# A change to a kernel

A Trainium2 kernel in Tile. Each change is traced through the code before it is run; then its result is given, and at the end why.

## The inputs

From the reference program:

~~~python
D_MODEL = 1024
BATCH = 1
SEQ = 1024
DEPTH = 1
DEC_BATCH = 8
DEC_SEQ = 16
PAST_LEN = 512
CHUNK = 64
LEFT_CHUNKS = 8
BAND = LEFT_CHUNKS * CHUNK
N_HEADS = 16
HEAD_DIM = 64
ATTN_WIDTH = N_HEADS * HEAD_DIM
ATTN_SCALE = HEAD_DIM ** -0.5
MAX_REL = 128
LRU_WIDTH = 1024
LRU_BLOCKS = 16
LRU_BLOCK = LRU_WIDTH // LRU_BLOCKS
CONV_W = 4
LRU_C = 8.0
PEER_HEADS = 8
N_KEYS = 128
N_EXPERTS = N_KEYS * N_KEYS
D_KEY = 256
HALF_KEY = D_KEY // 2
TOPK_HALF = 16
TOPK = 16
TOKEN_BLOCK = 128
EPS = 1e-6
NEG_INF = -1e30
IN_COLS = 3 * ATTN_WIDTH + 2 * LRU_WIDTH + 2 * D_MODEL
SPLITS = (ATTN_WIDTH, 2 * ATTN_WIDTH, 3 * ATTN_WIDTH, 3 * ATTN_WIDTH + LRU_WIDTH,
          3 * ATTN_WIDTH + 2 * LRU_WIDTH, 3 * ATTN_WIDTH + 2 * LRU_WIDTH + D_MODEL)
kernel_name = 'hybrid_stream_band_rglru_peer'
~~~

The reference program's inputs, by name, type and shape:

~~~text
x_prompt: float32 [1, 1024, 1024]
x_sample: float32 [8, 16, 1024]
cache_k: float32 [1, 8, 512, 16, 64]
cache_v: float32 [1, 8, 512, 16, 64]
state_conv: float32 [1, 8, 3, 1024]
state_lru: float32 [1, 8, 1024]
norm_mix: float32 [1, 1024]
w_in: float32 [1, 1024, 7168]
rel_table: float32 [1, 16, 257]
conv_w: float32 [1, 4, 1024]
conv_b: float32 [1, 1024]
lru_wr: float32 [1, 16, 64, 64]
lru_br: float32 [1, 1024]
lru_wi: float32 [1, 16, 64, 64]
lru_bi: float32 [1, 1024]
lru_lambda: float32 [1, 1024]
w_branch_attn: float32 [1, 1024, 1024]
w_branch_lru: float32 [1, 1024, 1024]
w_out: float32 [1, 1024, 1024]
norm_ffn: float32 [1, 1024]
peer_wq: float32 [1, 1024, 2048]
peer_keys1: float32 [1, 8, 128, 128]
peer_keys2: float32 [1, 8, 128, 128]
peer_u: float32 [1, 16384, 1024]
peer_v: float32 [1, 16384, 1024]
norm_final: float32 [1024]
~~~

## The kernel

This version passes the check below. Parts that the changes do not touch are left out, as marked.

~~~python
from collections import deque
from contextlib import ExitStack
import numpy as np
import concourse.bass as bass
import concourse.tile as tile
from concourse import mybir
from concourse._compat import with_exitstack
F32 = mybir.dt.float32
U32 = mybir.dt.uint32
I32 = mybir.dt.int32
U16 = mybir.dt.uint16
F32R = mybir.dt.float32r
F16 = mybir.dt.float16
BF16 = mybir.dt.bfloat16
ACTF = mybir.ActivationFunctionType
ALU = mybir.AluOpType
AX = mybir.AxisListType
D = 1024
KT = 8
NPB = 8
SB = 8
NB = 9
TT = NB * 128
NH = 16
EPS = 1e-6
NEG = -1e30
LOW = -3e38
GELU_A = 0.044715
# ... lines 29 to 41 stand in the diff
@with_exitstack
def kernel_body(ctx, tc, a):
    nc = tc.nc
# ... lines 45 to 51 stand in the diff
    sm_p = ctx.enter_context(tc.tile_pool(name="sm", bufs=4))
    dr_p = ctx.enter_context(tc.tile_pool(name="dr", bufs=1, space=bass.MemoryType.DRAM))
    ps_p = ctx.enter_context(tc.tile_pool(name="ps_p", bufs=2, space=bass.MemoryType.PSUM))
# ... lines 55 to 63 stand in the diff
    nc.sync.dma_start(far_s, a["far_s"])
    iota = const.tile([128, 128], F16, name="iota")
    P.iota(iota, pattern=[[1, 128]], base=0, channel_multiplier=0, allow_small_or_imprecise_dtypes=True)
    xr_last = const.tile([128, 8, 3], F32, name="xr_last")
    h_last = const.tile([128, 8], F32, name="h_last")
    V.memset(xr_last, 0.0)
    V.memset(h_last, 0.0)
    st_conv = const.tile([128, 8, 8, 3], F32, name="st_conv")
    nc.sync.dma_start(st_conv, a["st_conv"])
    st_lru = const.tile([128, 8, 8], F32, name="st_lru")
    nc.sync.dma_start(st_lru, a["st_lru"])
    conv_s = const.tile([128, 8, 8, 3], F32, name="conv_s")
    lru_s = const.tile([128, 8, 8], F32, name="lru_s")
    hb = const.tile([128, 2, 8], F32, name="hb")
    V.tensor_scalar(hb, par[:, B_R:B_I + 1, :], 0.5, None, op0=ALU.mult)
    sp = const.tile([128, 8], F32, name="sp")
    t0 = const.tile([128, 8], F32, name="sp0")
    t1 = const.tile([128, 8], F32, name="sp1")
    t2 = const.tile([128, 8], F32, name="sp2")
    lam = par[:, LAM, :]
    V.tensor_scalar(t0, lam, -1.0, None, op0=ALU.mult)
    V.tensor_tensor(t1, lam, t0, op=ALU.min)
    S.activation(t1, t1, ACTF.Exp)
    V.tensor_scalar(t2, t1, 2.0, None, op0=ALU.add)
    V.reciprocal(t2, t2)
    V.tensor_tensor(t1, t1, t2, op=ALU.mult)
    V.tensor_tensor(t2, t1, t1, op=ALU.mult)
    V.memset(sp, 1.0 / 17.0)
    for n in (15, 13, 11, 9, 7, 5, 3, 1):
        V.tensor_tensor(sp, sp, t2, op=ALU.mult)
        V.tensor_scalar(sp, sp, 1.0 / n, None, op0=ALU.add)
    V.scalar_tensor_tensor(sp, t1, 2.0, sp, op0=ALU.mult, op1=ALU.mult)
    V.scalar_tensor_tensor(sp, t0, 0.0, sp, op0=ALU.max, op1=ALU.add)
    sp4 = const.tile([128, 8], F32, name="sp4")
    V.tensor_scalar(sp4, sp, 4.0, None, op0=ALU.mult)
    sp4n = const.tile([128, 8], F32, name="sp4n")
    V.tensor_scalar(sp4n, sp, -4.0, None, op0=ALU.mult)
    xt_d = {b: dr_p.tile([128, D], F32, name=f"xt_d{b}") for b in range(NB)}
    s_d = {b: dr_p.tile([8, 128, 2, 128], F32, name=f"s_d{b}") for b in range(NB)}
    e_d = {b: dr_p.tile([128, 128], I32, name=f"e_d{b}") for b in GATHER}
# ... lines 104 to 113 stand in the diff
        V.tensor_tensor(q, r, r, op=ALU.mult)
        V.tensor_tensor(q, q, m, op=ALU.mult)
        V.tensor_scalar(q, q, -0.5, 1.5, op0=ALU.mult, op1=ALU.add)
        V.tensor_tensor(r, r, q, op=ALU.mult)
        return r
    def ssq(x, junk, q_=""):
        ss = sm_p.tile([128, 1], F32, name="ss" + q_)
        S.activation(junk, x, ACTF.Square, accum_out=ss)
        return ss
    def split(hi, lo, src, eng):
# ... lines 124 to 129 stand in the diff
        if hi is None:
# ... lines 131 to 137 stand in the diff
        T.matmul(out, r32(lh), r32(rh), start=first, stop=False)
        T.matmul(out, r32(lh), r32(rl), start=False, stop=False)
        T.matmul(out, r32(ll), r32(rh), start=False, stop=last)
    def proj(src, x, Tn):
        hi, lo = load_split(src)
        ps = ps_p.tile([128, Tn], F32, name="pp", tag="pp")
        for k in range(KT):
            mm3(ps, (hi[:, k, :], lo[:, k, :]), (x[:, 0, k, 0:Tn], x[:, 1, k, 0:Tn]), k == 0, k == KT - 1)
        return ps
    def transpose_in(x, dst, c0):
        pt = ps_s.tile([128, 8, 128], F32, name="tr", tag="S")
        for k in range(8):
            T.transpose(pt[:, k, :], x[:, k * 128:(k + 1) * 128], ident)
        split(dst[:, 0, :, c0:c0 + 128], dst[:, 1, :, c0:c0 + 128], pt, V)
    fill = deque()
    def tick(n=1):
# ... lines 154 to 160 stand in the diff
        Tp = len(pb) * 128
        samp = SB in blocks
        due = [0.0]
        def scr(shape, name, dt=F32):
            return mp["s"].tile(shape, dt, name=name, tag="s")
        def pair(name):
            return mp["big"].tile([128, 2, KT, Tn], F32, name=name, tag="big")
        def pj(src, x):
            ps = proj(src, x, Tn)
            due[0] += rate
            while due[0] >= 1.0:
                due[0] -= 1.0
                tick()
            return ps
        xn = pair("xn")
        gain = w_p.tile([128, D], F32, name="gain", tag="raw", bufs=RAW_BUFS)
        nc.sync.dma_start(gain, a["norm_mix"].to_broadcast([128, D]))
        for i, b in enumerate(blocks):
            x = w_p.tile([128, D], F32, name="x", tag="hi")
            nc.sync.dma_start(x, a["x"][b])
            xs = w_p.tile([128, D], F32, name="xs", tag="lo")
            r = rstd_of(ssq(x, xs))
            V.scalar_tensor_tensor(xs, x, r, gain, op0=ALU.mult, op1=ALU.mult)
            transpose_in(xs, xn, i * 128)
        ol = pair("ol")
        def lru_in(c):
            ps = pj(a["w_in"][CX + c], xn)
            bd = mp["b"].tile([128, 2, 128], F32, name="bd")
            nc.sync.dma_start(bd, a["lru_bd"][c])
            xr = scr([128, 3 + Tn], "xr")
            xc = scr([128, Tn], "xc")
            V.tensor_copy(xr[:, 0:3], xr_last[:, c, :])
            S.copy(xr[:, 3:3 + Tp], ps[:, 0:Tp])
            if samp:
                xq = sm_p.tile([128, 8, 19], F32, name="xq", bufs=1)
                V.tensor_copy(xq[:, :, 0:3], st_conv[:, c])
                S.copy(xq[:, :, 3:19], ps[:, Tp:Tn].rearrange("p (s t) -> p s t", s=8))
            V.tensor_copy(xr_last[:, c, :], xr[:, Tp:Tp + 3])
            V.tensor_scalar(xc[:, 0:Tp], xr[:, 0:Tp], par[:, CW0, c:c + 1], par[:, C_B, c:c + 1],
                            op0=ALU.mult, op1=ALU.add)
            for i in range(1, 4):
                V.scalar_tensor_tensor(xc[:, 0:Tp], xr[:, i:i + Tp], par[:, CW0 + i, c:c + 1], xc[:, 0:Tp],
                                       op0=ALU.mult, op1=ALU.add)
            if samp:
                V.tensor_copy(conv_s[:, c], xq[:, :, 16:19])
                xcs = xc[:, Tp:Tn].rearrange("p (s t) -> p s t", s=8)
                V.tensor_scalar(xcs, xq[:, :, 0:16], par[:, CW0, c:c + 1], par[:, C_B, c:c + 1],
                                op0=ALU.mult, op1=ALU.add)
                for i in range(1, 4):
                    V.scalar_tensor_tensor(xcs, xq[:, :, i:i + 16], par[:, CW0 + i, c:c + 1], xcs,
                                           op0=ALU.mult, op1=ALU.add)
            return bd, xc
# ... lines 213 to 223 left out
        def lru_gates(c, bd, xc, gb):
            pr = ps_p.tile([128, Tn], F32, name="pp", tag="pp")
            T.matmul(pr, bd[:, 0, :], xc, start=True, stop=True)
            tr = scr([128, Tn], "tr")
            S.activation(tr, pr, ACTF.Tanh, scale=0.5, bias=hb[:, 0, c:c + 1])
            pi = ps_p.tile([128, Tn], F32, name="pp", tag="pp")
            T.matmul(pi, bd[:, 1, :], xc, start=True, stop=True)
            ti = scr([128, Tn], "ti")
            S.activation(ti, pi, ACTF.Tanh, scale=0.5, bias=hb[:, 1, c:c + 1])
            av = scr([128, Tn], "av")
            S.activation(av, tr, ACTF.Exp, scale=sp4n[:, c:c + 1], bias=sp4n[:, c:c + 1])
            S.activation(tr, tr, ACTF.Tanh, scale=sp4[:, c:c + 1], bias=sp4[:, c:c + 1])
            V.scalar_tensor_tensor(xc, ti, 1.0, xc, op0=ALU.add, op1=ALU.mult)
            S.activation(ti, av, ACTF.Square)
            V.scalar_tensor_tensor(tr, ti, 1.0, tr, op0=ALU.add, op1=ALU.mult)
            S.activation(tr, tr, ACTF.Sqrt)
            V.scalar_tensor_tensor(xc, xc, 0.5, tr, op0=ALU.mult, op1=ALU.mult)
            h = ti
            V.tensor_tensor_scan(h[:, 0:Tp], av[:, 0:Tp], xc[:, 0:Tp], h_last[:, c:c + 1],
                                 op0=ALU.mult, op1=ALU.add)
            V.tensor_copy(h_last[:, c:c + 1], h[:, Tp - 1:Tp])
            if samp:
                bs = xc[:, Tp:Tn].rearrange("p (s t) -> p s t", s=8)[:, :, 0:1]
                as_ = av[:, Tp:Tn].rearrange("p (s t) -> p s t", s=8)[:, :, 0:1]
                ah = sm_p.tile([128, 8, 1], F32, name="ah")
                V.tensor_tensor(ah, as_, st_lru[:, c].unsqueeze(2), op=ALU.mult)
                V.tensor_tensor(bs, bs, ah, op=ALU.add)
                V.memset(as_, 0.0)
                V.tensor_tensor_scan(h[:, Tp:Tn], av[:, Tp:Tn], xc[:, Tp:Tn], 0.0,
                                     op0=ALU.mult, op1=ALU.add)
                V.tensor_copy(lru_s[:, c].unsqueeze(2),
# ... lines 255 to 263 stand in the diff
            tg = scr([128, Tn], "tg")
            S.activation(tg, pg, ACTF.Tanh, scale=0.5)
            return tg
        tgs = deque([gate(CGR), gate(CGR + 1)])
        for c in range(KT):
            tg = tgs.popleft()
            pm = pj(a["w_bl"][c], ol)
            V.scalar_tensor_tensor(tg, tg, 1.0, pm, op0=ALU.add, op1=ALU.mult)
            nc.sync.dma_start(mr_d[c], tg)
            if c + 2 < KT:
                tgs.append(gate(CGR + c + 2))
        oa = pair("oa")
        w0 = max(0, blocks[0] - 4)
        nprev = blocks[0] - w0
        q_d = dr_p.tile([8, 128, 128], F32, name="q_d") if samp else None
        def softmax(s, n, bias, near):
# ... lines 280 to 283 left out
            V.tensor_tensor(sn, sn, bias, op=ALU.add)
            mx = sm_p.tile([128, 1], F32, name="mx")
            V.tensor_reduce(out=mx, in_=sv, axis=AX.XY if n > 512 else AX.X, op=ALU.max, negate=True)
            p = scr([128, n], "p")
            sm = sm_p.tile([128, 1], F32, name="sum")
            S.activation(p.rearrange("p (a c) -> p a c", a=2) if n > 512 else p, sv, ACTF.Exp, bias=mx,
                         accum_out=sm)
            V.reciprocal(sm, sm)
            S.activation(p, p, ACTF.Copy, scale=sm)
            return p
        def turn(s, p, n):
            pT = scr([128, n // 128, 128], "pT")
            nk = n // 128
            for m in range(2 if nk > 4 else 1):
                n0, n1 = 4 * m, min(4 * m + 4, nk)
# ... lines 299 to 302 left out
        def qkv(hp, st):
            c0 = nprev * 128
            def q_():
# ... lines 306 to 310 left out
                st["b"] = bias = mp["b"].tile([128, 2, 256], F32, name="bias")
# ... lines 312 to 322 left out
            def k_():
                st["k"] = kT = mp["kv"].tile([128, nprev + nb, 128], F32, name="kT")
# ... lines 325 to 330 left out
            def v_():
                st["v"] = vv = mp["kv"].tile([128, nprev + nb, 128], F32, name="vv")
# ... lines 333 to 338 left out
                pt = ps_p.tile([128, 4, 128], F32, name="tr", tag="pp")
# ... lines 340 to 345 left out
        def prompt_unit(hp, st, i, b, e):
# ... lines 347 to 353 left out
                s = ps_s.tile([128, 2, 512], F32, name="S", tag="S")
# ... lines 355 to 362 left out
            def second(pT):
                if e == 0:
                    po_of[hp, i] = ps_p.tile([128, 128], F32, name="pp", tag="pp")
                po = po_of[hp, i]
# ... lines 367 to 373 left out
        held = {}
        def sample_unit(hg, sq):
            def load():
                if sq == 0:
                    held["k"] = mp["b"].tile([128, 4, 128], F32, name="kns", tag="kns", bufs=1)
                    nc.sync.dma_start(held["k"], a["k_all"][SB, hg * 4:hg * 4 + 4].rearrange("h c t -> c h t"))
                    held["v"] = mp["b"].tile([128, 4, 128], F32, name="vns", tag="vns", bufs=1)
                    nc.sync.dma_start(held["v"], a["v_all"][SB, :, hg * 4:hg * 4 + 4, :])
                    held["q"] = mp["b"].tile([128, 4, 128], F32, name="qs", tag="qs", bufs=1)
                    nc.sync.dma_start(held["q"], q_d[hg * 4:hg * 4 + 4].rearrange("h c t -> c h t"))
                    held["b"] = mp["b"].tile([128, 128], F32, name="bs1", tag="bs1", bufs=1)
# ... lines 385 to 397 left out
                s = ps_s.tile([128, 2, 512], F32, name="S", tag="S")
# ... lines 399 to 406 left out
            vns = {}
            def second(pT):
                po = ps_p.tile([128, 128], F32, name="pp", tag="pp")
# ... lines 410 to 418 left out
                pt = ps_p.tile([128, 4, 2, 16], F32, name="tr", tag="pp")
# ... lines 420 to 426 left out
        late = deque()
# ... lines 428 to 442 left out
        st = {}
        for f in qkv(0, st):
            f()
        for hp in range(8):
            units = [prompt_unit(hp, st, i, b, e) for i, b in enumerate(pb) for e in range(2)]
            if samp and hp >= 4:
                units += [sample_unit(0, 2 * (hp - 4)), sample_unit(0, 2 * (hp - 4) + 1)]
            st = {}
            more = deque(qkv(hp + 1, st) if hp < 7 else [gate_a(c) for c in range(2 if samp else KT)])
            n = len(more)
            for i, u in enumerate(units):
                k = (n * (i + 1)) // len(units) - (n * i) // len(units)
                step(u, [more.popleft() for _ in range(k)])
        if samp:
            for sq in range(8):
                step(sample_unit(1, sq), [gate_a(sq)] if sq >= 2 else ())
        while late:
            step(None)
        mg = pair("mg")
        for c in range(KT):
            tg = scr([128, Tn], "tg")
            nc.sync.dma_start(tg, tg_d[c])
            mr = scr([128, Tn], "mr")
            nc.sync.dma_start(mr, mr_d[c])
            pm = pj(a["w_ba"][c], oa)
# ... lines 468 to 493 stand in the diff
            qs = []
            for hf in range(2):
                pq = pj(a["wq"][2 * h + hf], xt2)
                q = scr([128, Tn], "pq")
                S.copy(q, pq)
                qs.append(q)
# ... lines 500 to 515 stand in the diff
        def head(h):
            def go():
                if h == 0:
                    st["v"] = tk.tile([128, 2, 8, 16], F32, name="val")
                    st["i"] = tk.tile([128, 2, 8, 16], U16, name="idx")
                sc = tk.tile([128, 2, 128], F32, name="sc", bufs=2)
                nc.sync.dma_start(sc, s_d[b][h])
                for hf in range(2):
                    v, ix = st["v"][:, hf], st["i"][:, hf]
                    V.max(v[:, h, 0:8], sc[:, hf, :])
                    V.max_index(ix[:, h, 0:8], v[:, h, 0:8], sc[:, hf, :])
                    V.match_replace(sc[:, hf, :], v[:, h, 0:8], sc[:, hf, :], LOW)
                    V.max(v[:, h, 8:16], sc[:, hf, :])
                    V.max_index(ix[:, h, 8:16], v[:, h, 8:16], sc[:, hf, :])
            return go
        def candidates():
            v1, v2 = st["v"][:, 0], st["v"][:, 1]
            st["c"] = cand = tk.tile([128, 8, 64], F32, name="cand")
            for dst, a0, na, nbb in ((0, 0, 1, 16), (16, 1, 3, 8), (40, 4, 4, 4), (56, 8, 8, 1)):
                V.tensor_tensor(
                    cand[:, :, dst:dst + na * nbb].rearrange("p h (a b) -> p h a b", a=na),
                    v1[:, :, a0:a0 + na].unsqueeze(3).to_broadcast([128, 8, na, nbb]),
                    v2[:, :, 0:nbb].unsqueeze(2).to_broadcast([128, 8, na, nbb]), op=ALU.add)
            st["ts"] = tk.tile([128, 8, 16], F32, name="ts")
            st["tp"] = tk.tile([128, 8, 16], U32, name="tp")
        def pick(h0):
            def go():
                ts, tp, cand = st["ts"], st["tp"], st["c"]
                for h in range(h0, h0 + 4):
                    V.max(ts[:, h, 0:8], cand[:, h, :])
                    V.max_index(tp[:, h, 0:8], ts[:, h, 0:8], cand[:, h, :])
                    V.match_replace(cand[:, h, :], ts[:, h, 0:8], cand[:, h, :], LOW)
                    V.max(ts[:, h, 8:16], cand[:, h, :])
                    V.max_index(tp[:, h, 8:16], ts[:, h, 8:16], cand[:, h, :])
            return go
        def ranks():
            tpf = st["tp"].rearrange("p h k -> p (h k)")
            pf = tk.tile([128, 128], F32, name="pf")
            V.tensor_copy(pf, tpf)
            m1 = tk.tile([128, 128], F32, name="m1")
            m2 = tk.tile([128, 128], F32, name="m2")
            m3 = tk.tile([128, 128], F32, name="m3")
            V.tensor_scalar(m1, pf, 16.0, None, op0=ALU.is_ge)
# ... lines 559 to 565 stand in the diff
                V.tensor_scalar(tf, m1, float(c1), float(c0), op0=ALU.mult, op1=ALU.add)
                V.scalar_tensor_tensor(tf, m2, float(c2), tf, op0=ALU.mult, op1=ALU.add)
                V.scalar_tensor_tensor(out, m3, float(c3), tf, op0=ALU.mult, op1=ALU.add)
            comb(sh, 15, -8, -4, -3)
            V.tensor_tensor(sh, tpf, sh, op=ALU.bitwise_and)
            V.tensor_copy(rb, sh)
            comb(sh, 4, -1, -1, -2)
            V.tensor_tensor(sh, tpf, sh, op=ALU.logical_shift_right)
            comb(ra, 0, -1, -5, -42)
            V.tensor_tensor(ra, ra, sh, op=ALU.add)
        def lookup(hf):
            def go():
                rk = st["ra"] if hf == 0 else st["rb"]
                xf = tk.tile([128, 8, 16], F32, name=f"xf{hf}", tag=f"m{1 + 2 * hf}")
# ... lines 580 to 586 stand in the diff
                    V.tensor_tensor(oh, oh, xf[:, 4 * q:4 * q + 4].unsqueeze(2).to_broadcast([128, 4, 16, 16]),
                                    op=ALU.mult)
                    V.tensor_reduce(out=res[:, 4 * q:4 * q + 4, :], in_=oh, axis=AX.X, op=ALU.add)
            return go
        def weights():
            ts = st["ts"]
            ii = [st["e", hf].rearrange("p h k -> p (h k)") for hf in range(2)]
            g = tk.tile([128, 8, 16], F32, name="gd", tag="pf")
            V.tensor_tensor(g, ts, ts[:, :, 0:1].to_broadcast([128, 8, 16]), op=ALU.subtract)
            S.activation(g, g, ACTF.Exp)
            sm = tk.tile([128, 8], F32, name="gs")
            V.tensor_reduce(out=sm, in_=g, axis=AX.X, op=ALU.add)
            V.reciprocal(sm, sm)
# ... lines 600 to 661 stand in the diff
        n0 = 4 * DENSE.index(b)
        st = {}
        def part(c, t4):
            def go():
                if c == 0 and t4 == 0:
                    st["t"] = gp["st"].tile([128, 4, 128], F32, name="tab")
                    nc.sync.dma_start(st["t"], tab_d[b])
# ... lines 669 to 690 stand in the diff
        xt2 = dp["x"].tile([128, 2, KT, Td], F32, name="xd")
        accs = []
        for i, b in enumerate(DENSE):
            x = w_p.tile([128, D], F32, name="xt", tag="lo")
            nc.sync.dma_start(x, xt_d[b])
            transpose_in(x, xt2, i * 128)
            acc = dp["x"].tile([128, D], F32, name=f"acc{i}")
            nc.sync.dma_start(acc, x2_d[b])
            accs.append(acc)
        def u_phase(e, gt):
            tick(2)
            ps = ps_p.tile([128, Td], F32, name="pp", tag="pp")
            hi, lo = load_split(a["peer_ut"][e])
            for k in range(KT):
                mm3(ps, (hi[:, k, :], lo[:, k, :]), (xt2[:, 0, k, :], xt2[:, 1, k, :]), k == 0, k == KT - 1)
            wh = dp["w"].tile([128, Td], F32, name="wh")
            wl = dp["w"].tile([128, Td], F32, name="wl")
            w = dp["w"].tile([128, Td], F32, name="wf", bufs=1)
            S.activation(w, ps, ACTF.Gelu_apprx_tanh)
            w3 = w.rearrange("p (c t) -> p c t", t=32)
            V.tensor_tensor(w3, w3, gt[:, :, e % ECH, :], op=ALU.mult)
            split(wh, wl, w, V)
            return wh, wl
        def load_v(e):
            vh = dp["v"].tile([128, D], F32, name="vh")
            vl = dp["v"].tile([128, D], F32, name="vl")
            return load_split(a["peer_v"][e], vh, vl, (128, D))
        def load_g(c):
# ... lines 719 to 734 stand in the diff
        for c in range(nch):
            for e in range(c * ECH + 1, (c + 1) * ECH):
                ws.append(u_phase(e, gt))
                vs.append(load_v(e))
            nxt = []
# ... lines 740 to 746 stand in the diff
            out = w_p.tile([128, D], F32, name="yo", tag="hi")
            finish(b, accs[i], out)
# ... lines 749 to 774 stand in the diff
    nc.sync.dma_start(a["lru_s"], lru_s)
def layout(inp):
    f = np.float32
    inp = {k: np.asarray(v) for k, v in inp.items()}
    def wt(w):
        n = w.shape[1] // 128
        return np.ascontiguousarray(w.reshape(8, 128, n, 128).transpose(2, 1, 0, 3))
    def pc(v):
# ... lines 783 to 793 stand in the diff
    i = np.arange(128)[:, None]
    j = np.arange(256)[None, :]
    bias = tab[:, np.clip(i + 128 - j, -128, 128) + 128]
    bias[:, 0:64, 192:256] = NEG
    d["bias_p"] = np.ascontiguousarray(bias)
    rows = np.arange(128)
    hl, qi = rows // 16, rows % 16
    heads = np.stack([hg * 8 + hl for hg in range(2)])
    d["far_s"] = np.ascontiguousarray(tab[heads, 256].T)
    kpos = 384 + np.arange(128)
    ix = np.clip(512 + qi[:, None] - kpos[None, :], -128, 128) + 128
    d["bias_s1"] = np.ascontiguousarray(tab[heads[:, :, None], ix[None]])
    b2 = np.full((2, 8, 128, 128), NEG, f)
    ix2 = qi[:, None] - np.arange(16)[None, :] + 128
    new = tab[heads[:, :, None], ix2[None]]
# ... lines 809 to 811 left out
    d["norm_ffn"] = inp["norm_ffn"].reshape(1, D)
    d["norm_final"] = inp["norm_final"].reshape(1, D)
    sc = inp["state_conv"][0]
    d["st_conv"] = np.ascontiguousarray(sc.reshape(8, 3, 8, 128).transpose(3, 2, 0, 1))
    d["st_lru"] = np.ascontiguousarray(inp["state_lru"][0].reshape(8, 8, 128).transpose(2, 1, 0))
    d["w_in"] = wt(inp["w_in"][0])
    d["w_ba"] = wt(inp["w_branch_attn"][0])
    d["w_bl"] = wt(inp["w_branch_lru"][0])
    d["w_o"] = wt(inp["w_out"][0])
    d["wq"] = wt(inp["peer_wq"][0])
    bd = np.zeros((8, 128, 2, 128), f)
    for n, w in enumerate((inp["lru_wr"][0], inp["lru_wi"][0])):
        for c in range(8):
            for e in range(2):
                bd[c, 64 * e:64 * e + 64, n, 64 * e:64 * e + 64] = w[2 * c + e]
    d["lru_bd"] = bd
    d["keysT"] = np.ascontiguousarray(
        np.stack([inp["peer_keys1"][0], inp["peer_keys2"][0]], axis=1).transpose(0, 3, 1, 2))
    ck = inp["cache_k"][0]
# ... lines 831 to 837 stand in the diff
_OUTS = {
    "y": (NB, 128, D), "k_all": (NB, 8, 128, 128), "v_all": (NB, 128, 8, 128),
    "conv_p": (128, 8, 3), "lru_p": (128, 8), "conv_s": (128, 8, 8, 3), "lru_s": (128, 8, 8),
}
def kernel(**inputs):
    import concourse.bacc as bacc
    from concourse.bass_utils import run_bass_kernel_spmd
    arrays = layout(inputs)
    nc = bacc.Bacc("TRN2", target_bir_lowering=False, num_devices=1)
    aps = {k: nc.dram_tensor(k, v.shape, mybir.dt.from_np(v.dtype), kind="ExternalInput").ap()
# ... lines 848 to 853 left out
    y = np.asarray(o["y"])
    k = np.asarray(o["k_all"]).transpose(0, 3, 1, 2).reshape(TT, D)
    v = np.asarray(o["v_all"]).reshape(TT, D)
    c = np.ascontiguousarray
    def rows(m, lo, hi, shape):
        return c(m[lo:hi]).reshape(shape)
    return (
        c(y[:8]).reshape(1, 1024, D), c(y[8]).reshape(8, 16, D),
        rows(k, 512, 1024, (1, 1, 512, 16, 64)), rows(v, 512, 1024, (1, 1, 512, 16, 64)),
        c(np.asarray(o["conv_p"]).transpose(2, 1, 0)).reshape(1, 1, 3, D),
        c(np.asarray(o["lru_p"]).T).reshape(1, 1, D),
# ... lines 865 to 868 left out
~~~

## The check

Each version is built for the chip and then run in the instruction-level simulator with its race detector on. The run must end, and the outputs must be finite and agree with the reference within bounds. A version can fail by a data race, a semaphore race, a deadlock, NaN or inf, wrong values, a read of memory that it has not written, or a refusal by the build. The simulator fills memory that was never written with NaN and refuses most reads of bytes that still belong to an earlier tile. Tile gives a tile its slot at its first write; tiles of one tag take their slots in the order in which the code first writes them, while other ready work may be reordered; a deadlock over slots is found when the kernel is built.

## Change 1, to the kernel above

~~~diff
--- before.py
+++ after.py
@@ -29,13 +29,13 @@
 GELU_C = 0.7978845608028654
 CQ, CK, CV, CX, CG, CGA, CGR = (8 * i for i in range(7))
 GROUPS = ((0, 1), (2, 3, 4, SB), (5, 6, 7))
-DENSE = (2, 3, 4, SB)
-GATHER = (0, 1, 5, 6, 7)
-UV_BUFS = 4
-RAW_BUFS = 3
-S_BUFS = (10, 8, 9)
+DENSE = (3, 4, SB, 7)
+GATHER = (0, 1, 2, 5, 6)
+ROW_BUFS = 6
+RAW_BUFS = 4
+S_BUFS = (10, 8, 8)
 RATE = (0, 0.4, 1.9)
-LO_DVE = 3
+LO_DVE = (1, 3, 3, 3)
 ECH = 4
 def r32(ap):
     return ap.bitcast(F32R)
@@ -45,7 +45,7 @@
     V, S, P, T = nc.vector, nc.scalar, nc.gpsimd, nc.tensor
     const = ctx.enter_context(tc.tile_pool(name="const", bufs=1))
     w_p = ctx.enter_context(tc.tile_pool(name="w", bufs=2))
-    g_p = ctx.enter_context(tc.tile_pool(name="g", bufs=UV_BUFS))
+    g_p = ctx.enter_context(tc.tile_pool(name="g", bufs=ROW_BUFS))
     res_p = ctx.enter_context(tc.tile_pool(name="res", bufs=1))
     sel_p = ctx.enter_context(tc.tile_pool(name="sel", bufs=1))
     tk = ctx.enter_context(tc.tile_pool(name="tk", bufs=1))
@@ -55,9 +55,9 @@
     ps_s = ctx.enter_context(tc.tile_pool(name="ps_s", bufs=3, space=bass.MemoryType.PSUM))
     ident = const.tile([128, 128], F32, name="ident")
     nc.sync.dma_start(ident, a["ident"])
-    par = const.tile([128, 8, 8], F32, name="par")
+    par = const.tile([128, 9, 8], F32, name="par")
     nc.sync.dma_start(par, a["par"])
-    (CW0, CW1, CW2, CW3, C_B, B_R, B_I, LAM) = range(8)
+    (CW0, CW1, CW2, CW3, C_B, B_R, B_I, LAM, GAIN) = range(9)
     far = const.tile([128, 16], F32, name="far")
     nc.sync.dma_start(far, a["far_p"])
     far_s = const.tile([128, 2], F32, name="far_s")
@@ -104,10 +104,11 @@
     g_d = {b: dr_p.tile([128, 128], F32, name=f"g_d{b}") for b in GATHER}
     tab_d = {b: dr_p.tile([128, 4, 128], F32, name=f"tab_d{b}") for b in DENSE}
     x2_d = {b: dr_p.tile([128, D], F32, name=f"x2_d{b}") for b in range(NB)}
-    def rstd_of(ss, q_=""):
+    def rstd_of(ss, q_="", r=None):
         m = sm_p.tile([128, 1], F32, name="rs_m" + q_)
         V.tensor_scalar(m, ss, 1.0 / D, EPS, op0=ALU.mult, op1=ALU.add)
-        r = sm_p.tile([128, 1], F32, name="rs_r" + q_)
+        if r is None:
+            r = sm_p.tile([128, 1], F32, name="rs_r" + q_)
         S.activation(r, m, ACTF.Sqrt)
         V.reciprocal(r, r)
         q = sm_p.tile([128, 1], F32, name="rs_q" + q_)
@@ -124,6 +125,7 @@
         S.copy(r32(hi), src)
         eng.tensor_tensor(r32(lo), src, hi, op=ALU.subtract)
     nw = [0]
+    phase = [0]
     def load_split(src, hi=None, lo=None, shape=(128, KT, 128)):
         raw = w_p.tile(list(shape), F32, name="raw", tag="raw", bufs=RAW_BUFS)
         nc.sync.dma_start(raw, src)
@@ -131,7 +133,7 @@
             hi = w_p.tile(list(shape), F32, name="hi", tag="hi")
             lo = w_p.tile(list(shape), F32, name="lo", tag="lo")
         nw[0] += 1
-        split(hi, lo, raw, V if nw[0] % LO_DVE == 0 else P)
+        split(hi, lo, raw, V if nw[0] % LO_DVE[phase[0]] == 0 else P)
         return hi, lo
     def mm3(out, l, r, first, last):
         (lh, ll), (rh, rl) = l, r
@@ -154,7 +156,7 @@
         for _ in range(n):
             if fill:
                 fill.popleft()()
-    def mixer(mp, blocks, rate):
+    def mixer(mp, blocks, t0, rate, after):
         nb = len(blocks)
         Tn = nb * 128
         pb = [b for b in blocks if b < NPB]
@@ -255,9 +257,11 @@
                               h[:, Tp:Tn].rearrange("p (s t) -> p s t", s=8)[:, :, 15:16])
             V.scalar_tensor_tensor(h, h, 0.5, gb, op0=ALU.mult, op1=ALU.mult)
             split(ol[:, 0, c, :], ol[:, 1, c, :], h, V)
+        st = lru_in(0)
         for c in range(KT):
-            st = lru_in(c)
+            nxt = lru_in(c + 1) if c + 1 < KT else None
             lru_gates(c, *st, lru_gelu(c))
+            st = nxt
         mr_d = dr_p.tile([KT, 128, Tn], F32, name=f"mr_d{blocks[0]}")
         def gate(col):
             pg = pj(a["w_in"][col], xn)
@@ -468,26 +472,41 @@
             V.scalar_tensor_tensor(tg, tg, 1.0, pm, op0=ALU.add, op1=ALU.mult)
             P.tensor_tensor(tg, mr, tg, op=ALU.add)
             split(mg[:, 0, c, :], mg[:, 1, c, :], tg, V)
-        yT = pair("yT")
+        xt2 = pair("xt2")
+        x2T = []
         for c in range(KT):
             pm = pj(a["w_o"][c], mg)
-            S.activation(yT[:, 0, c, :], pm, ACTF.Copy, scale=0.5)
-        xt2 = pair("xt2")
-        gain = w_p.tile([128, D], F32, name="gain", tag="raw", bufs=RAW_BUFS)
-        nc.sync.dma_start(gain, a["norm_ffn"].to_broadcast([128, D]))
-        for i, b in enumerate(blocks):
-            x2 = w_p.tile([128, D], F32, name="x2", tag="hi")
-            nc.sync.dma_start(x2, a["x"][b])
+            x2c = (mp["c"].tile([128, Tn], F32, name="x2c", tag="c") if c < 4 else
+                   mp["kv"].tile([128, Tn], F32, name="x2c", tag=("kT", "vv")[c % 2]))
+            x2T.append(x2c)
+            xT = scr([128, Tn], "xT")
+            nc.sync.dma_start(xT, a["xT"][c, :, t0:t0 + Tn])
+            V.scalar_tensor_tensor(x2c, pm, 0.5, xT, op0=ALU.mult, op1=ALU.add)
+            gc = par[:, GAIN, c:c + 1]
+            S.activation(r32(xt2[:, 0, c, :]), x2c, ACTF.Copy, scale=gc)
+            V.scalar_tensor_tensor(r32(xt2[:, 1, c, :]), x2c, gc, xt2[:, 0, c, :], op0=ALU.mult, op1=ALU.subtract)
+        rs = []
+        def tokens(i):
+            b = blocks[i]
             pt = ps_s.tile([128, 8, 128], F32, name="tr", tag="S")
             for k in range(8):
-                T.transpose(pt[:, k, :], yT[:, 0, k, i * 128:(i + 1) * 128], ident)
-            V.tensor_tensor(x2, x2, pt.rearrange("p a b -> p (a b)"), op=ALU.add)
-            nc.sync.dma_start(x2_d[b], x2)
-            xt = w_p.tile([128, D], F32, name="xt", tag="lo")
-            r = rstd_of(ssq(x2, xt))
-            V.scalar_tensor_tensor(xt, x2, r, gain, op0=ALU.mult, op1=ALU.mult)
-            nc.sync.dma_start(xt_d[b], xt)
-            transpose_in(xt, xt2, i * 128)
+                T.transpose(pt[:, k, :], x2T[k][:, i * 128:(i + 1) * 128], ident)
+            hs = []
+            ss = sm_p.tile([128, 2], F32, name="ss2")
+            for m in range(2):
+                x2 = scr([128, 512], "x2")
+                S.copy(x2, pt[:, 4 * m:4 * m + 4, :].rearrange("p k t -> p (k t)"))
+                nc.scalar.dma_start(x2_d[b][:, m * 512:m * 512 + 512], x2)
+                sq = scr([128, 512], "sq")
+                S.activation(sq, x2, ACTF.Square, accum_out=ss[:, m:m + 1])
+                hs.append((x2, sq))
+            V.tensor_tensor(ss[:, 0:1], ss[:, 0:1], ss[:, 1:2], op=ALU.add)
+            r = mp["b"].tile([128, 1], F32, name=f"r{i}", bufs=1)
+            rstd_of(ss[:, 0:1], "", r)
+            rs.append(r)
+            for m, (x2, xt) in enumerate(hs):
+                V.scalar_tensor_tensor(xt, x2, r, gain[:, m * 512:m * 512 + 512], op0=ALU.mult, op1=ALU.mult)
+                nc.scalar.dma_start(xt_d[b][:, m * 512:m * 512 + 512], xt)
         def wq(h):
             keys = mp["b"].tile([128, 2, 128], F32, name="keys", tag="bd")
             nc.sync.dma_start(keys, a["keysT"][h])
@@ -500,16 +519,23 @@
             return keys, qs
         def scores(h, keys, qs):
             for i, b in enumerate(blocks):
+                if i % 2 == 0:
+                    so = mp["b"].tile([128, 2, 2, 128], F32, name="so", tag=("kns", "vns")[i // 2], bufs=1)
                 sc = ps_p.tile([128, 2, 128], F32, name="pp", tag="pp")
                 for hf in range(2):
                     T.matmul(sc[:, hf, :], qs[hf][:, i * 128:(i + 1) * 128], keys[:, hf, :], start=True, stop=True)
-                so = scr([128, 2, 128], "so")
-                S.copy(so, sc)
-                nc.sync.dma_start(s_d[b][h], so)
+                S.activation(so[:, i % 2], sc, ACTF.Copy, scale=rs[i])
+                nc.scalar.dma_start(s_d[b][h], so[:, i % 2])
+        gain = w_p.tile([128, D], F32, name="gain", tag="raw", bufs=RAW_BUFS)
+        nc.sync.dma_start(gain, a["norm_ffn"].to_broadcast([128, D]))
         prev = wq(0)
+        for i in range(nb):
+            tokens(i)
         for h in range(8):
             nxt = wq(h + 1) if h < 7 else None
             scores(h, *prev)
+            if h in after:
+                after[h]()
             prev = nxt
     def select(b):
         st = {}
@@ -559,7 +585,7 @@
             V.tensor_scalar(m2, pf, 40.0, None, op0=ALU.is_ge)
             V.tensor_scalar(m3, pf, 56.0, None, op0=ALU.is_ge)
             st["ra"] = ra = tk.tile([128, 128], F32, name="ra")
-            st["rb"] = rb = tk.tile([128, 128], F32, name="rb")
+            st["rb"] = rb = tk.tile([128, 128], F32, name="rb", tag="pf")
             sh = tk.tile([128, 128], U32, name="sh")
             tf = tk.tile([128, 128], F32, name="tf")
             def comb(out, c0, c1, c2, c3):
@@ -580,7 +606,7 @@
                 V.tensor_copy(xf, st["i"][:, hf])
                 st["e", hf] = res = tk.tile([128, 8, 16], F32, name=f"i{hf}", tag=("m2", "tf")[hf])
                 for q in range(2):
-                    oh = tk.tile([128, 4, 16, 16], BF16, name="oh")
+                    oh = tk.tile([128, 4, 16, 16], BF16, name="oh", tag="cand")
                     V.tensor_tensor(oh.rearrange("p h k r -> p (h k) r"),
                                     rk[:, 64 * q:64 * q + 64].unsqueeze(2).to_broadcast([128, 64, 16]),
                                     iota[:, 0:16].unsqueeze(1).to_broadcast([128, 64, 16]), op=ALU.is_equal)
@@ -600,62 +626,69 @@
             V.tensor_tensor(g, g, sm.unsqueeze(2).to_broadcast([128, 8, 16]), op=ALU.mult)
             gf = g.rearrange("p h k -> p (h k)")
             if b in DENSE:
-                pt = ps_p.tile([128, 4, 128], F32, name="tr", tag="pp")
-                for n, src in enumerate((ii[0], ii[1], gf)):
-                    T.transpose(pt[:, n, :], src, ident)
-                tab = tk.tile([128, 4, 128], F32, name="tab")
-                S.copy(tab[:, 0:2, :], pt[:, 0:2, :])
-                gh = tk.tile([128, 128], F16, name="gh")
-                S.activation(gh, pt[:, 2, :], ACTF.Copy, scale=16384.0)
-                V.tensor_copy(tab[:, 2, :], gh)
-                V.scalar_tensor_tensor(tab[:, 3, :], pt[:, 2, :], 16384.0, tab[:, 2, :],
-                                       op0=ALU.mult, op1=ALU.subtract)
-                nc.sync.dma_start(tab_d[b], tab)
+                fill.insert(min(3, len(fill)), lambda: tables(ii, gf))
             else:
                 ei = tk.tile([128, 128], I32, name="ei", tag="ra")
                 V.scalar_tensor_tensor(ei, ii[0], 128.0, ii[1], op0=ALU.mult, op1=ALU.add)
                 nc.sync.dma_start(e_d[b], ei)
                 nc.sync.dma_start(g_d[b], gf)
+        def tables(ii, gf):
+            pt = ps_p.tile([128, 4, 128], F32, name="tr", tag="pp")
+            for n, src in enumerate((ii[0], ii[1], gf)):
+                T.transpose(pt[:, n, :], src, ident)
+            tab = tk.tile([128, 4, 128], F32, name="tab", tag="cand")
+            S.copy(tab[:, 0:2, :], pt[:, 0:2, :])
+            gh = tk.tile([128, 128], F16, name="gh")
+            S.activation(gh, pt[:, 2, :], ACTF.Copy, scale=16384.0)
+            V.tensor_copy(tab[:, 2, :], gh)
+            V.scalar_tensor_tensor(tab[:, 3, :], pt[:, 2, :], 16384.0, tab[:, 2, :],
+                                   op0=ALU.mult, op1=ALU.subtract)
+            rc = tk.tile([128, 128], F32, name="rc", tag="m1")
+            V.tensor_scalar(rc, tab[:, 2, :], 1e-30, None, op0=ALU.max)
+            V.reciprocal(rc, rc)
+            V.tensor_tensor(tab[:, 3, :], tab[:, 3, :], rc, op=ALU.mult)
+            nc.sync.dma_start(tab_d[b], tab)
         return ([head(h) for h in range(8)] + [candidates, pick(0), pick(4), ranks, lookup(0), lookup(1), weights])
     def finish(b, x2, tmp, q_=""):
         r = rstd_of(ssq(x2, tmp, q_), q_)
         nc.sync.dma_start(tmp, a["norm_final"].to_broadcast([128, D]))
         V.scalar_tensor_tensor(x2, x2, r, tmp, op0=ALU.mult, op1=ALU.mult)
         nc.sync.dma_start(a["y"][b], x2)
-    def gather(b, fused_gelu):
-        NBAT = 2
+    def gather_rows(table, ei, j):
+        t = g_p.tile([128, D], F32, name="row", tag="g")
+        P.indirect_dma_start(out=t, out_offset=None, in_=table,
+                             in_offset=bass.IndirectOffsetOnAxis(ap=ei[:, j:j + 1], axis=0))
+        return t
+    def gather(b):
         ei = sel_p.tile([128, 128], I32, name="ei")
         nc.sync.dma_start(ei, e_d[b])
+        hh = sel_p.tile([128, 128], F32, name="hh")
+        xt = res_p.tile([128, D], F32, name="xt")
+        nc.sync.dma_start(xt, xt_d[b])
+        for j in range(128):
+            u = gather_rows(a["peer_u"], ei, j)
+            V.scalar_tensor_tensor(u, u, 1.0, xt, op0=ALU.mult, op1=ALU.mult, accum_out=hh[:, j:j + 1])
         g = sel_p.tile([128, 128], F32, name="gw")
         nc.sync.dma_start(g, g_d[b])
-        xt = res_p.tile([128, D], F32, name="xt")
-        nc.sync.dma_start(xt, xt_d[b])
         x2 = res_p.tile([128, D], F32, name="x2")
         nc.sync.dma_start(x2, x2_d[b])
-        for j0 in range(0, 128, NBAT):
-            tiles = []
-            hh = sm_p.tile([128, NBAT], F32, name="hh")
-            for j in range(NBAT):
-                uv = g_p.tile([128, 2 * D], F32, name="uv", tag="g")
-                P.indirect_dma_start(out=uv, out_offset=None, in_=a["uv"],
-                                     in_offset=bass.IndirectOffsetOnAxis(ap=ei[:, j0 + j:j0 + j + 1], axis=0))
-                V.scalar_tensor_tensor(uv[:, 0:D], uv[:, 0:D], 1.0, xt, op0=ALU.mult, op1=ALU.mult,
-                                       accum_out=hh[:, j:j + 1])
-                tiles.append(uv)
-            q = sm_p.tile([128, NBAT], F32, name="gq")
-            if fused_gelu:
-                S.activation(q, hh, ACTF.Gelu_apprx_tanh)
-                V.tensor_tensor(q, q, g[:, j0:j0 + NBAT], op=ALU.mult)
-            else:
-                V.tensor_tensor(q, hh, hh, op=ALU.mult)
-                V.tensor_scalar(q, q, GELU_A, 1.0, op0=ALU.mult, op1=ALU.add)
-                V.tensor_tensor(q, q, hh, op=ALU.mult)
-                S.activation(q, q, ACTF.Tanh, scale=GELU_C)
-                V.scalar_tensor_tensor(q, q, 1.0, hh, op0=ALU.add, op1=ALU.mult)
-                V.scalar_tensor_tensor(q, q, 0.5, g[:, j0:j0 + NBAT], op0=ALU.mult, op1=ALU.mult)
-            for j in range(NBAT):
-                V.scalar_tensor_tensor(x2, tiles[j][:, D:2 * D], q[:, j:j + 1], x2, op0=ALU.mult, op1=ALU.add)
-        finish(b, x2, xt, "g")
+        q = sel_p.tile([128, 128], F32, name="q")
+        if b in GROUPS[2]:
+            S.activation(q, hh, ACTF.Gelu_apprx_tanh)
+            V.tensor_tensor(q, q, g, op=ALU.mult)
+        else:
+            V.tensor_tensor(q, hh, hh, op=ALU.mult)
+            V.tensor_scalar(q, q, GELU_A, 1.0, op0=ALU.mult, op1=ALU.add)
+            V.tensor_tensor(q, q, hh, op=ALU.mult)
+            S.activation(q, q, ACTF.Tanh, scale=GELU_C)
+            V.scalar_tensor_tensor(q, q, 1.0, hh, op0=ALU.add, op1=ALU.mult)
+            V.scalar_tensor_tensor(q, q, 0.5, g, op0=ALU.mult, op1=ALU.mult)
+        for j in range(128):
+            v = gather_rows(peer_v, ei, j)
+            V.scalar_tensor_tensor(x2, v, q[:, j:j + 1], x2, op0=ALU.mult, op1=ALU.add)
+        tmp = g_p.tile([128, D], F32, name="yf", tag="g")
+        finish(b, x2, tmp, "g")
+    peer_v = a["peer_v"].rearrange("e p d -> (e p) d")
     NCH = 4 * len(DENSE)
     G_d = dr_p.tile([NCH, 128, 128, 32], F32, name="G_d")
     def build_g(gp, b):
@@ -669,22 +702,28 @@
                 if t4 == 0:
                     st["s"] = gp["st"].tile([128, 128, 32], F32, name="st")
                 tab, sg = st["t"], st["s"]
-                pg = ps_p.tile([128, 4, 128], F32, name="pg", tag="pp")
+                oh = gp["oh"].tile([128, 4, 3, 128], F16, name="oh1")
                 for j in range(4):
                     t = c * 32 + t4 * 4 + j
-                    oh = gp["oh"].tile([128, 3, 128], F16, name="oh1")
-                    P.tensor_scalar(oh[:, 0, :], iota, tab[:, 1, t:t + 1], None, op0=ALU.is_equal)
-                    for n in range(2):
-                        V.tensor_scalar(oh[:, 1 + n, :], iota, tab[:, 0, t:t + 1], tab[:, 2 + n, t:t + 1],
-                                        op0=ALU.is_equal, op1=ALU.mult)
-                    for n in range(2):
-                        T.matmul(pg[:, j, :], oh[:, 0, :], oh[:, 1 + n, :], start=(n == 0), stop=(n == 1))
-                S.activation(sg[:, :, t4 * 4:t4 * 4 + 4].rearrange("p i t -> p t i"), pg, ACTF.Copy,
-                             scale=2.0 ** -14)
-                if t4 == 7:
-                    nc.sync.dma_start(G_d[n0 + c], sg)
+                    P.tensor_scalar(oh[:, j, 0, :], iota, tab[:, 1, t:t + 1], None, op0=ALU.is_equal)
+                    V.tensor_scalar(oh[:, j, 1, :], iota, tab[:, 0, t:t + 1], tab[:, 2, t:t + 1],
+                                    op0=ALU.is_equal, op1=ALU.mult)
+                    S.activation(oh[:, j, 2, :], oh[:, j, 1, :], ACTF.Copy, scale=tab[:, 3, t:t + 1])
+                later.append(lambda: products(c, t4, oh, sg))
+                if len(later) > 1:
+                    later.popleft()()
             return go
-        return [part(c, t4) for c in range(4) for t4 in range(8)]
+        def products(c, t4, oh, sg):
+            pg = ps_p.tile([128, 4, 128], F32, name="pg", tag="pp")
+            for j in range(4):
+                for n in range(2):
+                    T.matmul(pg[:, j, :], oh[:, j, 0, :], oh[:, j, 1 + n, :], start=(n == 0), stop=(n == 1))
+            S.activation(sg[:, :, t4 * 4:t4 * 4 + 4].rearrange("p i t -> p t i"), pg, ACTF.Copy,
+                         scale=2.0 ** -14)
+            if t4 == 7:
+                nc.sync.dma_start(G_d[n0 + c], sg)
+        later = deque()
+        return [part(c, t4) for c in range(4) for t4 in range(8)] + [lambda: later.popleft()()]
     def dense(dp):
         nd = len(DENSE)
         Td = nd * 128
@@ -719,16 +758,20 @@
             gt = dp["g"].tile([128, NCH, ECH, 32], F32, name="gt")
             nc.sync.dma_start(gt, G_d[:, :, c * ECH:(c + 1) * ECH, :].rearrange("n p i t -> p n i t"))
             return gt
-        def v_phase(ws, vs):
-            for i in range(nd):
-                po = ps_s.tile([128, 2, 512], F32, name="S", tag="S")
+        kept = [ps_s.tile([128, 2, 512], F32, name="S", tag="S") for _ in range(2)]
+        def v_phase(c, ws, vs):
+            for i in (2, 0, 3, 1):
+                held = i < len(kept)
+                po = kept[i] if held else ps_s.tile([128, 2, 512], F32, name="S", tag="S")
                 c1 = slice(i * 128, i * 128 + 128)
                 for n, ((wh, wl), (vh, vl)) in enumerate(zip(ws, vs)):
                     for q, (l, r) in enumerate(((wh, vh), (wh, vl), (wl, vh))):
                         for m in range(2):
                             T.matmul(po[:, m, :], r32(l[:, c1]), r32(r[:, m * 512:m * 512 + 512]),
-                                     start=(n == 0 and q == 0), stop=(n == ECH - 1 and q == 2))
-                V.tensor_tensor(accs[i], accs[i], po.rearrange("p m c -> p (m c)"), op=ALU.add)
+                                     start=(n == 0 and q == 0 and (c == 0 or not held)),
+                                     stop=(n == ECH - 1 and q == 2 and (c == nch - 1 or not held)))
+                if not held or c == nch - 1:
+                    V.tensor_tensor(accs[i], accs[i], po.rearrange("p m c -> p (m c)"), op=ALU.add)
         nch = 128 // ECH
         gt = load_g(0)
         ws, vs = [u_phase(0, gt)], [load_v(0)]
@@ -740,7 +783,7 @@
             if c + 1 < nch:
                 gt = load_g(c + 1)
                 nxt = [u_phase((c + 1) * ECH, gt)]
-            v_phase(ws, vs)
+            v_phase(c, ws, vs)
             ws = nxt
             vs = [load_v((c + 1) * ECH)] if nxt else []
         for i, b in enumerate(DENSE):
@@ -749,26 +792,33 @@
     es_g = ExitStack()
     gp = {}
     for n, blocks in enumerate(GROUPS):
+        phase[0] = n
         if n == 2:
             gp["st"] = es_g.enter_context(tc.tile_pool(name="st", bufs=1, side="right", reuse_waits="tile"))
-            gp["oh"] = es_g.enter_context(tc.tile_pool(name="oh", bufs=4, side="right", reuse_waits="tile"))
-            for b in DENSE:
+            gp["oh"] = es_g.enter_context(tc.tile_pool(name="oh", bufs=2, side="right", reuse_waits="tile"))
+            for b in DENSE[0:3]:
                 fill.extend(build_g(gp, b))
         with ExitStack() as es:
             mp = {}
-            for nm, bufs in (("big", 2), ("s", S_BUFS[n]), ("kv", 2), ("b", 2)) + ((("c", 3),) if SB in blocks else ()):
+            for nm, bufs in (("big", 2), ("s", S_BUFS[n]), ("kv", 2), ("b", 2), ("c", 5 if SB in blocks else 4)):
                 mp[nm] = es.enter_context(tc.tile_pool(name=f"{nm}{n}", bufs=bufs, reuse_waits="tile"))
-            mixer(mp, blocks, RATE[n])
-        tick(len(fill))
+            late = select(DENSE[3]) if n == 2 else []
+            mixer(mp, blocks, sum(len(g) for g in GROUPS[:n]) * 128, RATE[n], dict(enumerate(late[:8])))
+        if late:
+            fill.extendleft(late[:7:-1])
+            fill.extend(build_g(gp, DENSE[3]))
+        tick(10 ** 6)
         for b in blocks:
-            fill.extend(select(b))
+            if b != DENSE[3]:
+                fill.extend(select(b))
     es_g.close()
     with ExitStack() as es:
         dp = {nm: es.enter_context(tc.tile_pool(name=f"d{nm}", bufs=bufs, reuse_waits="tile"))
               for nm, bufs in (("x", 1), ("w", ECH + 1), ("v", ECH), ("g", 2))}
+        phase[0] = 3
         dense(dp)
     for b in GATHER:
-        gather(b, b not in GROUPS[0])
+        gather(b)
     nc.sync.dma_start(a["conv_p"], xr_last)
     nc.sync.dma_start(a["lru_p"], h_last)
     nc.sync.dma_start(a["conv_s"], conv_s)
@@ -783,11 +833,14 @@
         return v.reshape(8, 128).T
     d = {}
     d["x"] = np.concatenate([inp["x_prompt"].reshape(8, 128, D), inp["x_sample"].reshape(1, 128, D)])
+    order = [b for g in GROUPS for b in g]
+    d["xT"] = np.ascontiguousarray(d["x"][order].reshape(TT, 8, 128).transpose(1, 2, 0))
     d["ident"] = np.eye(128, dtype=f)
     cw = inp["conv_w"][0]
     d["par"] = np.ascontiguousarray(np.stack(
         [pc(cw[i]) for i in range(4)]
-        + [pc(inp["conv_b"][0]), pc(inp["lru_br"][0]), pc(inp["lru_bi"][0]), pc(inp["lru_lambda"][0])], axis=1))
+        + [pc(inp["conv_b"][0]), pc(inp["lru_br"][0]), pc(inp["lru_bi"][0]), pc(inp["lru_lambda"][0]),
+           pc(inp["norm_ffn"].reshape(D))], axis=1))
     d["norm_mix"] = inp["norm_mix"].reshape(1, D)
     tab = inp["rel_table"][0]
     d["far_p"] = np.ascontiguousarray(np.broadcast_to(tab[:, 256], (128, 16)))
@@ -831,7 +884,7 @@
     d["cache_k"] = np.ascontiguousarray(ck.reshape(8, 512, 8, 128).transpose(0, 2, 3, 1))
     d["cache_v"] = np.ascontiguousarray(
         inp["cache_v"][0].reshape(8, 4, 128, 8, 128).transpose(0, 3, 2, 1, 4))
-    d["uv"] = np.concatenate([inp["peer_u"][0], inp["peer_v"][0]], axis=1)
+    d["peer_u"] = inp["peer_u"][0]
     d["peer_ut"] = np.ascontiguousarray(inp["peer_u"][0].reshape(128, 128, 8, 128).transpose(0, 3, 2, 1))
     d["peer_v"] = inp["peer_v"][0].reshape(128, 128, D)
     return d
~~~

### Trace

1. Hunks in order.
 - Constants: `DENSE = (3, 4, SB, 7)`, `GATHER = (0, 1, 2, 5, 6)`, `ROW_BUFS`, `RAW_BUFS = 4`, `S_BUFS`, `LO_DVE` as a tuple.
 - `par` grows to nine columns; `rstd_of` takes `r`; `load_split` reads `phase`.
 - `mixer` gains `t0` and `after`; the `lru_in` loop is pipelined by one.
 - Tail of `mixer`: `yT` goes; `x2T` tiles in tags "c", "kT", "vv"; `tokens(i)`; scores scaled by `rs[i]` into "kns"/"vns".
 - `select`: tags `rb`→"pf", `oh`→"cand"; the table code becomes `tables`, inserted into `fill`.
 - `gather`: separate row gathers of `peer_u` and `peer_v`.
 - `build_g`: one-hot by four, products delayed by one, 33 items.
 - `dense`: two `kept` PSUM tiles accumulate over all chunks.
 - Main loop: `late = select(DENSE[3])`, heads run through `after`, the rest through `fill`.
 - `layout`: `xT`, the extra `par` column, `peer_u`.

2. `xT`: `order` is 0,1,2,3,4,8,5,6,7; `reshape(TT, 8, 128).transpose(1, 2, 0)` gives [c, channel, token]. `t0` is 0, 256, 768, and `Tn` is 256, 512, 384, so the last slice ends at 1152 = `TT`. Closed. `par` stacks 4+4+1 = 9 rows for `GAIN` = 8. Closed.

3. Do the `x2c` tiles run out of slots? c = 0..3 take four of tag "c" (4 or 5 bufs). c = 4, 6 take "kT", c = 5, 7 take "vv", with `kv` at 2 bufs each, and the attention readers of older kT/vv are already issued. Shapes [128, Tn] are no larger than [128, nprev+nb, 128]. All eight live until `tokens`. Closed by `tag=("kT", "vv")[c % 2]`.

4. `gain` in tag "raw" is written before `prev = wq(0)`, which loads two raws beside it; with 4 bufs there is room, and `tokens` reads `gain` before `wq(1)` is written. The scores are linear in xt2, so multiplying by `rs[i]` per token partition restores the normalisation: in `scores` the partitions of `sc` are tokens, as are those of `r`. Closed.

5. PSUM in `dense`: "S" has 3 slots. Order (2, 0, 3, 1) in chunk 0: po2, kept0, po3, then kept1 takes the slot po2 leaves after its add. After that kept0 and kept1 hold two slots, and one serves po2 and po3 of every chunk. Tile allocates from a free pool, so this proceeds. Could another `first_mm` clear the kept groups' bits? The Trainium skill says `first_mm` clears a whole bank on the quadrants written; each kept half m is 512 fp32, a bank of its own, and `start` is true only at c == 0. Closed.

6. `tab[:, 3]` becomes a ratio. If `gh` is 0, rc = 1e30 and the residual, below about 3e-8, gives about 3e22, finite; `oh[:, j, 2]` is then 0 times it, 0. Otherwise it is residual/gh, and the product is the old residual. Closed. The reads of `pt` are on ACT and VectorE, not GpSimd, so the PSUM access is legal.

7. `build_g` order within one block: `part` k builds its one-hots, then `later.popleft()()` runs the products of k-1; `oh` has 2 bufs and two are live. The lambda binds `oh` and `sg` of that call of `go`. The 33rd item drains the last. `sg` of c = 1 is first written after the c = 0 DMA has been issued. Closed.

8. Deferred `tables`: who writes `tab_d[b]` before `part(0, 0)` reads it? Writer: `nc.sync.dma_start(tab_d[b], tab)` in `tables`, run from `fill.insert(min(3, len(fill)), ...)`, that is, after three further items. Reader: `nc.sync.dma_start(st["t"], tab_d[b])` at c == 0, t4 == 0.
 For b = 3 and 4, the three items are heads of the next select. Those heads write only val, idx and sc, so "m2", "tf" and "pf" survive until `tables`. For b = 8, the three items are the first parts of `build_g(3)`, whose table is already written; `build_g(8)` begins 66 items after `build_g(3)` begins. These three close.

9. For b = 7 the order differs. After the mixer of n == 2: `fill.extendleft(late[:7:-1])` puts candidates, pick, pick, ranks, lookup, lookup, weights in front in that order; then L leftover items; then `fill.extend(build_g(gp, DENSE[3]))`, 33 items. When `weights` runs, `fill` holds L + 33 items, and `tables` goes to index 3. If L is at least 3, `tables` precedes `part(0, 0)`; if L is 0, the order is `part(0,0)`, `part(0,1)`, `part(0,2)`, `tables`. What is L?

10. Items at the start of group 2: `tick(10 ** 6)` emptied the queue after group 1; then selects of 2, 3, 4, 8 give 4 × 15 = 60, the insertions for 3, 4, 8 add 3, and `build_g` for `DENSE[0:3]` adds 3 × 33 = 99. Total 162.
 Ticks: each `pj` adds 1.9 to `due`. Printed calls: `lru_in` 8, `gate` 8, w_bl 8, w_ba 8, w_o 8, wq 16, making 56. The bodies of `lru_gelu`, `qkv` and `gate_a` are left out; the remaining column groups of `w_in` (CQ, CK, CV, CG, CGA) need 40 projections. If they go through `pj`, the total is 96, and 96 × 1.9 = 182 ticks. The passing version had 60 + 4 × 32 = 188 items for that same rate, which fits a rate set for about 96 calls.
 182 exceeds 162, so the queue empties around call 86, inside the `wq` heads, and L = 0. For L of 3 or more at most 84 calls may tick, so 12 of the 40 unseen projections would have to bypass `pj`. Even one whole group of 8 bypassing leaves 88 × 1.9 = 167, still above 162.

11. Consequence with L = 0: `part(0, 0)` for block 7 traces a DMA from `tab_d[7]`, a DRAM tile with no earlier write anywhere: `tab_d[b]` is written only in `tables`. Tracking sees a read followed by a write, so nothing moves the write ahead. The table never holds valid data when read; the chunks of block 7 would be built from memory never written.

12. Remaining places. The late heads share bufs=1 `tk` tags with fill selects: 63 items are gone after 34 `pj` calls, long before `scores`, so no two selects interleave. `hh`, `q` and `x2` in `gather` are written before use; `accum_out=hh[:, j:j + 1]` covers all 128 columns. The "g" tag holds one row at a time plus `tmp`. Space: `g` shrinks by 8 KiB (24,576 against 32,768 bytes) and `tk` loses `oh`, `tab` and `rb`, while raw gains 4 KiB, `oh1` 3 KiB and "c" up to 6 KiB; the total cannot be formed from the printed pools.

13. Weighing: the only failing order found is `part(0, 0)` of block 7 ahead of `tables` of block 7. It is fixed by the Python trace, not by timing, and hangs only on the unseen projections using `pj`, which the old item count supports. The expected first failure is a read of the never-written `tab_d[7]`.

Verdict before the run: it reads memory that it has not written, or goes out of bounds (chance of passing: 14 in 100).

### Result

The version produced NaN or inf.

~~~text
NonfiniteError: tab_d7_171 has 65536 nan elements, 100%
~~~

## Trying a fix

Steps 9 to 11 found this fault. `tab_d7` is the table of block 7, and 65536 is its 128 × 4 × 128 elements: all still unwritten. A repair has to run `tables` for block 7 before `build_g(gp, DENSE[3])` joins `fill`.

~~~diff
--- before.py
+++ after.py
@@ -807,4 +807,5 @@
         if late:
             fill.extendleft(late[:7:-1])
+            tick(10 ** 6)
             fill.extend(build_g(gp, DENSE[3]))
         tick(10 ** 6)
~~~

The added `tick(10 ** 6)` empties `fill`, including the `tables` item that `weights` inserts while the queue drains. The write of `tab_d[7]` is therefore traced before the read in `part(0, 0)`, whatever number of items was left over. It adds no tile, so the space total stays. The remaining risk is a second fault hidden behind the NaN, in `gather`, the kept sums of `dense` or the bounds on the outputs; none was found in the printed code. Chance of passing: 86 in 100.

The patched version passed the check.

The run confirms that block 7's table is now written before it is read. It does not test the other hunks alone, nor a chip, on which the patched version was not run. The patch cures the fault and gives up the three-item delay between `weights` and `tables` for block 7: only items left over from before can still stand between them. Calling `tables` directly in `weights` for that block would also mend it. "has to run" is too strong: standing ahead of `part(0, 0)` suffices.

## Why change 1 failed

Tile tracks dependencies from the accesses traced so far, so a later write cannot feed an earlier read. In the kernel before the change `weights` wrote `tab_d[b]` itself, and every dense select was queued before any `build_g`.

A chip would be harmed too (not run): the DMA would load stale DRAM as indices and weights for block 7, since the order is fixed in the program.

The trace in hindsight. Steps 8 to 10 decided it: the delayed `tables`, the order for block 7, and the count of 162 items against 182 ticks. The deciding counts in steps 9 and 10 recount correctly, as does the limit of 84 calls for three leftovers.

Step 10 rested on left-out bodies (`lru_gelu`, `qkv`, `gate_a`) for 40 of the 96 projections; the failing run settles that fewer than three items were left over. Step 3's count for tag "c" also rested on left-out lines.

Three slips. In step 8, `build_g(8)` begins 67 items after `build_g(3)` begins, not 66, because `tables` for block 8 is inserted between them. In step 12, "The "g" tag holds one row at a time plus `tmp`" is false: `ROW_BUFS = 6`, so up to six rows can be in flight. Also in step 12, "63 items are gone after 34 `pj` calls" leaves out the three `part` items ahead of `tables` for block 8: it is the 66th item and runs in call 35, still long before `scores`. None touches the finding. No second fault was named, and the patched version showed none.

To carry over. When a change defers a producer into a shared work queue at a fixed offset, list the queue at the moment of insertion for each block, the case with nothing left over included, and check that the first consumer stands behind the insertion point.
